# A change to a kernel

A Trainium2 kernel in raw Bass. Each change is traced through the code before it is run; then its result is given, and at the end why.

## The inputs

From the reference program:

~~~python
D_MODEL = 1024
BATCH = 1
SEQ = 256
DEPTH = 2
GRID_W = 64
ROPE_THETA = 10000.0
BLK = 128
N_BRANCH = 4
HEAD_DIM = 64
BRANCH_W = 512
LN_EPS = 1e-5
NEG_INF = -1e30
SWA_HEADS = 8
SWA_KV_HEADS = 2
SWA_WINDOW = 128
MLA_HEADS = 8
MLA_Q_RANK = 384
MLA_KV_RANK = 256
MLA_NOPE = 64
MLA_ROPE = 32
MLA_V = 64
DIFF_HEADS = 4
DIFF_QK = 64
DIFF_V = 128
NAT_HEADS = 8
NAT_KR_MAX = 8
NAT_KC = 16
PEER_HEADS = 8
PEER_NKEYS = 128
PEER_EXPERTS = PEER_NKEYS * PEER_NKEYS
PEER_DKEY = 256
PEER_TOPK = 16
PEER_TOK_BLK = 128
DN_ALPHA = (2 * DEPTH) ** 0.25
DN_BETA = (8 * DEPTH) ** -0.25
IN_WIDTHS = (
    SWA_HEADS * HEAD_DIM, SWA_KV_HEADS * HEAD_DIM, SWA_KV_HEADS * HEAD_DIM,
    MLA_Q_RANK, MLA_KV_RANK, MLA_ROPE,
    DIFF_HEADS * 2 * DIFF_QK, DIFF_HEADS * 2 * DIFF_QK, DIFF_HEADS * DIFF_V,
    NAT_HEADS * HEAD_DIM, NAT_HEADS * HEAD_DIM, NAT_HEADS * HEAD_DIM,
)
IN_SPLITS = tuple(int(v) for v in np.cumsum(IN_WIDTHS)[:-1])
D_IN = int(sum(IN_WIDTHS))
D_FF = 2816
def setup_inputs(seed=0):
    out = dict(first_inputs(seed))
    for name, value in second_inputs(seed + 1).items():
        if name != "x":
            out[name + "_2"] = value
    return out
def setup_inputs(seed=0):
    import zlib
    import numpy as np
    out = dict(_drawn_inputs(seed))
    spreads = {}
    factors = {'ada_b': 4.914,
     'swa_sink': 8.0,
     'mla_q_norm': 8.0,
     'mla_q_up': 7.953,
     'mla_kv_norm': 8.0,
     'mla_kv_up': 3.57,
     'diff_lambda_q1': 8.0,
     'diff_lambda_k1': 8.0,
     'diff_lambda_q2': 8.0,
     'diff_lambda_k2': 8.0,
     'diff_subln': 8.0,
     'nat_rpb': 8.0,
     'w_gate': 2.84,
     'ada_b_2': 3.763,
     'norm_mix_2': 8.0,
     'norm_ffn_2': 6.911,
     'gdn_norm_2': 8.0,
     'pool_scale_2': 2.851,
     'att_q_norm_2': 8.0,
     'att_k_norm_2': 8.0,
     'ffn_conv_b_2': 24.926}
    for name, (base, spread) in spreads.items():
        noise = np.random.default_rng([zlib.crc32(name.encode()), seed]).standard_normal(out[name].shape)
        drawn = base * np.exp(spread * noise) if base else spread * noise
        out[name] = jnp.asarray(drawn.astype(out[name].dtype))
    for name, factor in factors.items():
        out[name] = (out[name] * factor).astype(out[name].dtype)
    return out
~~~

## The kernel

This version passes the check below. Parts that the changes do not touch are left out, as marked.

~~~python
import itertools
import math
from contextlib import ExitStack, contextmanager
import concourse.bass as bass
from concourse import mybir
F32 = mybir.dt.float32
U32 = mybir.dt.uint32
FR = mybir.dt.float32r
ACT = mybir.ActivationFunctionType
ALU = mybir.AluOpType
AX = mybir.AxisListType
REDUCE = bass.bass_isa.ReduceOp
P = 128
# ... lines 14 to 29 left out
EARLY, LATE = 20, 6
NKEYS = 128
class Chain:
    def __init__(self, engine, sem, base=0):
        self.engine, self.sem, self.base, self.n = engine, sem, base, 0
# ... lines 35 to 41 left out
    def sb(self, name, shape, dt=F32):
        return self.stack.enter_context(self.nc.sbuf_tensor(f"{self.name}_{name}", shape, dt))
# ... lines 44 to 49 left out
def runs_of(sems):
# ... lines 51 to 53 left out
    return [range(first, last + 1) for first, last in zip(firsts, lasts)]
# ... lines 55 to 82 left out
        self.memory, self.at = memory, 0
# ... lines 84 to 89 left out
class Parts:
# ... lines 91 to 93 left out
    def write_hi(self, act, at, value):
        return act.activation(self.hi[at], value, ACT.Copy)
    def write_lo(self, dve, at, value):
        return dve.tensor_tensor(self.lo[at], value, self.hi[at].bitcast(F32), ALU.subtract)
# ... lines 98 to 104 left out
class Pieces:
    K = 4
# ... lines 107 to 142 left out
        at = bass.ds(col, self.CW)
# ... lines 144 to 174 left out
class TurnedNorm:
# ... lines 176 to 198 left out
    def turn_rows(self, pe):
        pe.wait_ge(self.row_in, 16)
        pe.transpose(self.ps[:, 0, 0, 0:2 * KD], self.rows[:], self.g.ident[0:2 * KD, 0:2 * KD]).then_inc(self.row_turned, 1)
    def turn(self, pe, b, after_columns=True):
        if after_columns:
            pe.wait_ge(self.cols_done, 1)
        for h in range(2):
            pe.wait_ge(self.u_done[b], h + 1 if b else 1)
            for k in range(h * 4, h * 4 + 4):
                mm = pe.transpose(self.ps[:, b, k], self.u[:, b, k * P:(k + 1) * P], self.g.ident[:])
# ... lines 209 to 241 left out
    def second_rows(self, dve, link):
        dve.wait_ge(self.root_done, 2)
        link(dve.reciprocal(self.rstd[:, 1], self.sd[:, 1]))
        for h in range(2):
# ... lines 246 to 248 left out
            else:
                ins = dve.tensor_scalar(self.u[:, 1, at], self.x[:, 1, at], self.mv[:, 1, 0:1], self.rstd[:, 1],
                                        ALU.subtract, ALU.mult)
# ... lines 252 to 275 left out
def first_norm(nc, name, g, consts, c_all, x_in, ada_w, ada_b, x, uP, memory, ahead):
    WIDE, HK, UNITS = 512, KD // 2, 2 * D // 512
    ON_VECTOR, ON_TENSOR = (0, 1), (2, 3)
    with stage(nc, name) as s:
        c16 = s.sb("c16", [P, 2, KD])
        room = Room(memory[0])
        wide = [Room(memory[1]).tile(KD, WIDE), s.sb("wide", [P, KD, WIDE])[:], room.tile(KD, WIDE), room.tile(KD, WIDE)]
# ... lines 283 to 297 left out
        with nc.Block() as block:
            @block.sync
            def _(sync):
                def load_wide(v, h):
                    at = slice(h * HK, (h + 1) * HK)
                    sync.dma_start(wide[v][:, at], w[:, at, v * WIDE:(v + 1) * WIDE]).then_inc(wide_in[v][h], 16)
# ... lines 304 to 314 left out
            def _(pe):
                def row_products(j, h):
                    v = ON_TENSOR[j]
                    pe.wait_ge(wide_in[v][h], 16)
                    for k in range(h * HK, (h + 1) * HK):
                        mm = pe.matmul(ps_r[0:1, j], g.silu[:, 0, k:k + 1], wide[v][:, k], start=k == 0, stop=k == KD - 1)
# ... lines 321 to 336 left out
                pe.transpose(ps_c[:, 2 * KD:4 * KD], bias[:], g.ident[0:2 * KD, 0:2 * KD]).then_inc(bias_turned, 1)
# ... lines 338 to 350 left out
            def _(act):
                act.dma_start(g.ident[:], consts[0]).then_inc(ident_in, 16)
# ... lines 353 to 359 left out
                for j in range(2):
                    act.wait_ge(row_summed, j + 1)
                    act.activation(row[:, j], ps_r[0:1, j], ACT.Copy).then_inc(row_done, 1)
# ... lines 363 to 367 left out
            def _(dve):
                link = Chain(dve, link_v)
                def add_up(j):
                    v, h = divmod(j, 2)
                    dve.wait_ge(wide_in[v][h], 16)
                    for k in range(h * HK, (h + 1) * HK):
                        scalar = g.silu[:, 0, k:k + 1]
                        if k == 0:
                            link(dve.tensor_scalar(acc[:, v], wide[v][:, k], scalar, None, ALU.mult))
                        else:
                            link(dve.scalar_tensor_tensor(out=acc[:, v], in0=wide[v][:, k], scalar=scalar, in1=acc[:, v],
# ... lines 379 to 402 left out
def turn_in(pe, ps, src, chunks, ident, ready, turned, first=0):
    bank = first
    for b in range(TB):
        pe.wait_ge(ready, b + 1)
        for c0 in range(0, chunks, 4):
            for c in range(c0, min(c0 + 4, chunks)):
                mm = pe.transpose(ps[:, bank, (c - c0) * P:(c - c0 + 1) * P], src[:, b, c * P:(c + 1) * P], ident[:])
            mm.then_inc(turned, 1)
            bank += 1
def turn_out(act, ps, dst, chunk0, chunks, turned, done=None, first=0):
    bank = first
    for b in range(TB):
        for c0 in range(0, chunks, 4):
            n = min(4, chunks - c0)
            act.wait_ge(turned, bank - first + 1)
            ins = act.activation(dst[:, chunk0 + c0:chunk0 + c0 + n, b * P:(b + 1) * P],
                                 ps[:, bank, 0:n * P].rearrange("p (c t) -> p c t", c=n), ACT.Copy)
# ... lines 420 to 434 left out
def project_and_prepare(nc, name, g, xP, pre, proj, scratch, qsw, q_gain, kv_gain, q_up, kv_up, mq, mkv, kcat, rope64, rope32):
    NW, HALVES, CHUNKS = IN_W, 2, len(IN_ORDER)
# ... lines 437 to 440 left out
    with stage(nc, name) as s:
# ... lines 442 to 459 left out
        with nc.Block() as block:
# ... lines 461 to 474 left out
            def _(pe):
# ... lines 476 to 488 left out
                for n in range(CHUNKS):
# ... lines 490 to 499 left out
                    if n == 4:
                        turn_in(pe, ps_h, cn, CH, g.ident, cn_done, turned)
# ... lines 502 to 507 left out
            def _(act):
                def copy_out(n):
                    at = IN_ORDER[n] * NW
                    act.wait_ge(pieces.used, n * HALVES + (HALVES + 2))
                    act.activation(proj[:, :, at:at + NW], ps[:, n % 2, :, 0:NW], ACT.Copy).then_inc(copied, 1)
                def ups_out(b):
                    for bank, (dst, width) in enumerate(((mq, QW), (mq, QW), (mkv, KVW), (mkv, KVW))):
                        h = bank % 2
                        act.wait_ge(mm_done, 4 * b + bank + 1)
                        act.activation(dst[:, b, h * width:(h + 1) * width], ps_h[:, bank, 0:width], ACT.Copy).then_inc(up_done, 1)
# ... lines 518 to 620 left out
def attend(nc, name, g, proj, qsw, mq, mkv, kcat, out, masks, nat_rows, sink_row, lams_rows, lam_init, subln_row, outP, then_load):
# ... lines 622 to 655 left out
    with stage(nc, name) as s:
# ... lines 657 to 667 left out
        qkT = s.sb("qkT", [P, 2, 2, 2 * T])
# ... lines 669 to 698 left out
        with nc.Block() as block:
# ... lines 700 to 724 left out
            def _(pe):
                def turn(i, j):
                    kind, h = STEPS[i]
                    rows = MLA_QK if kind == "mla" else P
                    if j < blocks(kind):
# ... lines 730 to 734 left out
                        for b in range(TB):
                            q, k = sources(kind, h, b)[j]
                            pe.transpose(ps_t[0:rows, b * P:(b + 1) * P], q, g.ident[:])
                            mm = pe.transpose(ps_t[0:rows, T + b * P:T + (b + 1) * P], k, g.ident[:])
                        mm.then_inc(turned, 1)
                def scores(i):
# ... lines 741 to 744 left out
                    for hh in range(2):
                        for b in range(TB):
                            if kind == "mla":
                                q, k = qkT[0:MLA_QK, i % 2, hh, b * P:(b + 1) * P], qkT[0:MLA_QK, i % 2, hh, T:2 * T]
                            else:
                                q = qkT[hh * 64:(hh + 1) * 64, i % 2, 0, b * P:(b + 1) * P]
                                k = qkT[hh * 64:(hh + 1) * 64, i % 2, 0, T:2 * T]
                            mm = pe.matmul(ps_s[:, i % 2, 2 * hh + b], q, k, start=True, stop=True)
                    mm.then_inc(qk_done, 1)
                def turn_probs(i):
# ... lines 755 to 758 left out
                    for t in range(4):
                        for kb in range(TB):
                            mm = pe.transpose(ps_p[:, (2 * t + kb) * P:(2 * t + kb + 1) * P],
                                              prob[:, i % 2, t, kb * P:(kb + 1) * P], g.ident[:])
# ... lines 763 to 775 left out
                def late_turn(i):
# ... lines 777 to 785 left out
                    for c in range(4):
                        mm = pe.transpose(ps_t[:, c * P:(c + 1) * P], out[:, b, at + c * P:at + (c + 1) * P], g.ident[:])
# ... lines 788 to 803 left out
                for b in range(TB):
                    for c in range(4):
                        mm = pe.transpose(ps_s[:, b, :, :].rearrange("p a b -> p (a b)")[:, c * P:(c + 1) * P],
                                          out[:, b, at + c * P:at + (c + 1) * P], g.ident[:])
                    mm.then_inc(final_turned, 1)
            @block.scalar
            def _(act):
                def turn_copy(i):
# ... lines 812 to 815 left out
                    for j in range(blocks(kind)):
                        act.wait_ge(turned, turned_before[i] + j + 1)
                        act.activation(qkT[0:rows, i % 2, j], ps_t[0:rows], ACT.Copy).then_inc(qkT_done, 1)
# ... lines 819 to 835 left out
                def probs_copy(i):
# ... lines 837 to 839 left out
                    act.activation(pT[:, i % 2, HALF:], ps_p[:, HALF:], ACT.Copy).then_inc(pT_act_done, 1)
# ... lines 841 to 867 left out
            def _(dve):
# ... lines 869 to 875 left out
                def lambda_rest():
                    dve.wait_ge(lam_exp, 1)
                    link(dve.tensor_tensor(nlam[:], lexp[:, 1:2], lexp[:, 0:1], ALU.subtract))
                    link(dve.tensor_tensor(nlam[:], nlam[:], linit[:, 0:1], ALU.subtract))
                    link(dve.tensor_scalar(subln[:], subln[:], linit[:, 1:2], None, ALU.mult))
                def maxima(i):
# ... lines 882 to 902 left out
                    else:
                        link(dve.tensor_reduce(mx[:, i % 2], ps_s[:, i % 2], AX.X, ALU.max))
# ... lines 905 to 926 left out
                def norm_diff():
                    dve.wait_ge(out_done, PER_KIND)
                    dout = out[:, :, BR["diff"]:BR["diff"] + 512]
                    for b in range(TB):
                        link(dve.tensor_tensor(dsq, dout[:, b], dout[:, b], ALU.mult))
                        link(dve.tensor_reduce(dss[:, b], dsq.rearrange("p (h e) -> p h e", h=4), AX.X, ALU.add))
# ... lines 933 to 969 left out
class MergeWeights(Ahead):
    NW, PER = 512, 3
# ... lines 972 to 1032 left out
def merge_branches(nc, name, uP, oP, pre, merged, mod, then_load):
    NW, NB = MergeWeights.NW, 4
# ... lines 1035 to 1135 left out
class Residual:
# ... lines 1137 to 1155 left out
        at = slice(h * 512, (h + 1) * 512)
# ... lines 1157 to 1160 left out
        link(dve.scalar_tensor_tensor(out=r, in0=self.x[:, b, at], scalar=DN_ALPHA, in1=r, op0=ALU.mult, op1=ALU.add))
# ... lines 1162 to 1165 left out
    def centre(self, dve, link, b):
        dve.wait_ge(self.rows_in, 16 if self.held else 32)
        link(dve.scalar_tensor_tensor(out=self.r[:, b], in0=self.r[:, b], scalar=self.mv[:, b, 0:1], in1=self.g[:],
                                      op0=ALU.subtract, op1=ALU.mult))
# ... lines 1170 to 1172 left out
        link(dve.scalar_tensor_tensor(out=self.x[:, b], in0=self.r[:, b], scalar=self.sd[:, b], in1=self.b[:],
                                      op0=ALU.mult, op1=ALU.add))
# ... lines 1175 to 1183 left out
        at = slice(h * 512, (h + 1) * 512)
# ... lines 1185 to 1191 left out
def turn_project_norm(nc, name, g, src, pre, x, gate_row, ln_rows, row, gain_cols, uP, uT, ahead, room=None, spare=None, parts_too=True):
    NW, NQ = 512, 4
    with stage(nc, name) as s:
# ... lines 1195 to 1201 left out
        parts = [parts_of(q) for q in range(NQ)]
# ... lines 1203 to 1210 left out
        with nc.Block() as block:
# ... lines 1212 to 1218 left out
            def _(pe):
                for b in range(TB):
                    for h in range(2):
                        for c in range(4 * h, 4 * h + 4):
                            mm = pe.transpose(ps_t[:, b, h, (c - 4 * h) * P:(c - 4 * h + 1) * P], src[:, b, c * P:(c + 1) * P], g.ident[:])
                        mm.then_inc(turned, 1)
                for b in range(TB):
# ... lines 1226 to 1228 left out
                    for q in range(NQ):
# ... lines 1230 to 1240 left out
                stay_awake(pe, y[:, 0, 0:T], g.ident[:], x[:, 0, 0:T], 2)
            @block.scalar
            def _(act):
# ... lines 1244 to 1255 left out
                for q in range(1, NQ):
# ... lines 1257 to 1272 left out
            def _(dve):
# ... lines 1274 to 1290 left out
                for q in range(1, NQ):
# ... lines 1292 to 1313 left out
def choose_and_gate(nc, name, g, uT, uP, pre, keys, slotT, us, kept, table, room, then_load):
    H, K = PEER_H, TOPK
    RING = pre.slots
    GRP, ON_ACT, GROUPS = 4, 2, T // 4
    WIDE, NARROW = 4, 4
# ... lines 1319 to 1322 left out
    with stage(nc, name) as s:
# ... lines 1324 to 1362 left out
        with nc.Block() as block:
# ... lines 1364 to 1379 left out
            def _(pe):
# ... lines 1381 to 1406 left out
                def turn_slots(b):
                    pe.wait_ge(slots_done, b + 1)
                    for j in range(3):
                        mm = pe.transpose(ps[:, b, j * P:(j + 1) * P], slots[:, b, j], g.ident[:])
# ... lines 1411 to 1435 left out
            def _(act):
                def scores_out(n):
# ... lines 1438 to 1440 left out
                    act.activation(scores[:, n % 2], ps_s[:, n % 2, 0:TB * NKEYS].rearrange("p (b n) -> p b n", b=TB),
                                   ACT.Copy).then_inc(sc_done, 1)
# ... lines 1443 to 1448 left out
                def slots_out(b):
                    act.wait_ge(turned, b + 1)
                    act.activation(slotT[:, :, b * P:(b + 1) * P], ps[:, b, 0:3 * P].rearrange("p (c t) -> p c t", c=3),
                                   ACT.Copy).then_inc(slots_kept, 1)
# ... lines 1453 to 1466 left out
                def gates_out(n):
                    act.wait_ge(gates_done, n + 1)
                    act.activation(table[:, :, n * GRP:(n + 1) * GRP], ps_g[:, n % 2].rearrange("p (t i) -> p i t", t=GRP),
                                   ACT.Copy).then_inc(gates_kept, 1)
                for at in u_halves:
                    uP.write_hi(act, at, uT[at]).then_inc(uP_hi, 1)
                for n in range(PEER_G):
# ... lines 1474 to 1476 left out
                    act.activation(qT[:, n % 2], ps_q[:, n % 2, 0:T], ACT.Copy).then_inc(qT_done, 1)
# ... lines 1478 to 1497 left out
            def _(dve):
# ... lines 1499 to 1524 left out
                for b in range(TB):
                    link(dve.tensor_copy(sub_f[:], sub_i[:, b]))
                    pair = sub[:, b].rearrange("p (h two) k -> p h two k", two=2)
                    wide = cand[:, :, 0:WIDE * K].rearrange("p h (i j) -> p h i j", i=WIDE)
                    narrow = cand[:, :, WIDE * K:].rearrange("p h (i j) -> p h i j", j=NARROW)
                    dve.tensor_tensor(wide, pair[:, :, 0, 0:WIDE].unsqueeze(3).to_broadcast([P, H, WIDE, K]),
# ... lines 1531 to 1534 left out
                    dve.tensor_tensor(e[:], top[:], top[:, :, 0:1].to_broadcast([P, H, K]), ALU.subtract).then_inc(shifted, 1)
# ... lines 1536 to 1540 left out
                    link(dve.scalar_tensor_tensor(out=half_f[:, 0], in0=pos_f[:, 2], scalar=float(WIDE * K // NARROW - WIDE), in1=pos_f[:, 1],
                                                  op0=ALU.subtract, op1=ALU.max))
                    link(dve.tensor_scalar(edge[:], half_f[:, 0], float(NARROW), float(WIDE * (K - NARROW)), ALU.mult, ALU.add))
                    link(dve.scalar_tensor_tensor(out=place[:], in0=half_f[:, 0], scalar=float(K), in1=edge[:], op0=ALU.mult, op1=ALU.min))
                    link(dve.tensor_tensor(half_f[:, 1], pos_f[:, 0], place[:], ALU.subtract))
                    fpair = ranked[:].rearrange("p (h two) k -> p h two k", two=2)
                    for j in range(2):
                        dve.tensor_tensor(hit[:, j], fpair[:, :, j].unsqueeze(2).to_broadcast([P, H, K, K]),
                                          half_f[:, j].unsqueeze(3).to_broadcast([P, H, K, K]), ALU.subtract).then_inc(apart, 1)
                    dve.wait_ge(exp_done, b + 1)
                    link(dve.tensor_reduce(tot[:], e[:], AX.X, ALU.add))
# ... lines 1552 to 1554 left out
                    for j in range(2):
                        dve.wait_ge(apart_abs, 2 * b + j + 1)
                        ins = dve.tensor_reduce(slots[:, b, j], hit[:, j].rearrange("p h k m -> p (h k) m"), AX.X, ALU.min)
# ... lines 1558 to 1571 left out
def experts(nc, name, uP, table, kept, sources, pre_v, y, silu, ada, mods, spread, gate_row, gain_row):
# ... lines 1573 to 1578 left out
    with stage(nc, name) as s:
# ... lines 1580 to 1591 left out
        def v_users(n, c):
            last = n - 2 if n < EARLY - 1 else n - 1
            return 0 if last < 0 else 2 * last + c + 1
# ... lines 1595 to 1619 left out
        with nc.Block() as block:
# ... lines 1621 to 1690 left out
            def _(act):
# ... lines 1692 to 1696 left out
                def early(n):
                    act.wait_ge(pre_v.loaded[n % RING], (n // RING + 1) * 16)
                    for c in range(2):
                        act.wait_ge(v_used, 2 + v_users(n, c))
                        act.activation(v_part(n, c)[0], pre_v.tiles[n % RING][0][:, c * 512:(c + 1) * 512], ACT.Copy).then_inc(v_hi, 1)
# ... lines 1702 to 1735 left out
            def _(dve):
# ... lines 1737 to 1741 left out
                def early(n):
# ... lines 1743 to 1746 left out
                    for c in range(2):
                        hi, lo = v_part(n, c)
                        dve.wait_ge(v_hi, n * 2 + (c + 1))
                        dve.tensor_tensor(lo, pre_v.tiles[n % RING][0][:, c * 512:(c + 1) * 512], hi.bitcast(F32), ALU.subtract).then_inc(v_split, 1)
# ... lines 1751 to 1776 left out
def residual_norm_turn(nc, name, g, x, y, kept, gate_row, ln_rows, row, gain_cols, uP, uT, ahead):
    with stage(nc, name) as s:
# ... lines 1779 to 1784 left out
        with nc.Block() as block:
# ... lines 1786 to 1792 left out
            def _(pe):
# ... lines 1794 to 1796 left out
                stay_awake(pe, y[:, 0, 0:T], g.ident[:], x[:, 0, 0:T], 2)
# ... lines 1798 to 1828 left out
GDN_H, GDN_D = 4, 128
NPROB = GDN_H * TB
# ... lines 1831 to 1842 left out
def delta_inputs(nc, name, g, hT, uP, pre, pre_z, small, pool, zp, qkT, vT, rates, spread, out, ahead):
# ... lines 1844 to 1846 left out
    with stage(nc, name) as s:
# ... lines 1848 to 1872 left out
        with nc.Block() as block:
# ... lines 1874 to 1883 left out
            def _(pe):
# ... lines 1885 to 1917 left out
                for b in range(TB):
                    mm = pe.transpose(ps_ba[:, BA_T + b * 8:BA_T + (b + 1) * 8], ba8[:, b * P:(b + 1) * P],
                                      g.ident[0:2 * GDN_H, 0:2 * GDN_H])
# ... lines 1921 to 1951 left out
            def _(act):
                link = Chain(act, link_a)
                def raw_out(n):
# ... lines 1955 to 1957 left out
                    act.activation(raw[:, n % 2, PAD:], ps_x[:, n % 2, 0:T], ACT.Copy).then_inc(raw_done, 1)
# ... lines 1959 to 1973 left out
                act.activation(ba8[:], ps_ba[0:2 * GDN_H, 0:T], ACT.Copy).then_inc(ba_kept, 1)
# ... lines 1975 to 1977 left out
                link(act.activation(ba[:], ps_ba[:, BA_T:BA_T + 16].rearrange("p (b h) -> p b h", b=TB), ACT.Copy))
# ... lines 1979 to 2003 left out
                act.activation(zp[:, :, 512:], ps_z[:], ACT.Copy).then_inc(zpool_kept, 1)
                act.wait_ge(pk_done, 1)
                act.activation(pooled[:], ps_n[:], ACT.Copy).then_inc(pooled_done, 1)
                act.wait_ge(z_done, 4)
                act.activation(zp[:, :, 0:512], ps_x[:], ACT.Copy)
            @block.vector
            def _(dve):
# ... lines 2011 to 2016 left out
                                                       in1=conv[:, n], op0=ALU.mult, op1=ALU.add)
                        if j < PAD - 1:
                            link(ins)
                    ins.then_inc(conv_done, 1)
                def z_lo(i):
                    dve.wait_ge(pre_z.loaded[Z_ORDER[i]], 16)
                    dve.wait_ge(hi_done, i + 1)
                    zw[i % 2].write_lo(dve, slice(None), pre_z.tiles[Z_ORDER[i]][0][:]).then_inc(lo_done, 1)
                def one_over(at):
                    link(dve.reciprocal(sq[:, at], sq[:, at]))
                link(dve.memset(raw[:, :, 0:PAD], 0.0))
                dve.memset(eps[:], RMS_EPS)
                dve.memset(ones[:], 1.0).then_inc(set_up, 1)
                dve.wait_ge(small.loaded, small.all)
                convolve(0)
                convolve(1)
                dve.wait_ge(ba_out, 1)
                link(dve.tensor_tensor(pos[:], ba[:, :, GDN_H:], dtb[:].unsqueeze(1).to_broadcast([P, TB, GDN_H]), ALU.add))
                link(dve.tensor_scalar(absa[:], pos[:], -1.0, None, ALU.mult))
                dve.tensor_tensor(absa[:], absa[:], pos[:], ALU.max).then_inc(a_done, 1)
                link(dve.tensor_scalar(pos[:], pos[:], 0.0, None, ALU.max))
                convolve(2)
                dve.wait_ge(sp_done, 1)
                link(dve.tensor_tensor(pos[:], pos[:], absa[:], ALU.add))
                link(dve.tensor_tensor(decay[:], pos[:], alog[:].unsqueeze(1).to_broadcast([P, TB, GDN_H]), ALU.mult))
                link(dve.tensor_scalar(decay[:], decay[:], -1.0, None, ALU.mult))
                dve.sem_inc(g_done, 1)
                convolve(3)
                dve.tensor_copy(spread[:, 0], rates[:, 0].unsqueeze(2).to_broadcast([P, NPROB, P]))
                convolve(4)
                dve.tensor_copy(spread[:, 1], decay[:].rearrange("p b h -> p (b h)").unsqueeze(2).to_broadcast([P, NPROB, P]))
                convolve(5)
                z_lo(0)
                convolve(6)
                dve.wait_ge(gc_done, 1)
                dve.tensor_copy(rates[:, 1], ps_ba[:, GC:GC + NPROB])
                dve.tensor_scalar(rates[:, 2], ps_ba[:, GC:GC + NPROB], -1.0, None, ALU.mult)
                convolve(7)
                z_lo(1)
                for n in range(8, QKV_TILES):
                    convolve(n)
                dve.wait_ge(root_done, 1)
                one_over(slice(0, 4))
                dve.scalar_tensor_tensor(out=qkT[:, 0:4], in0=sq[:, 0:4], scalar=float(GDN_D) ** -0.5, in1=conv[:, 0:4],
                                         op0=ALU.mult, op1=ALU.mult)
                z_lo(2)
                dve.wait_ge(root_done, 2)
                one_over(slice(4, 6))
                z_lo(3)
                one_over(slice(6, 8))
                dve.tensor_tensor(qkT[:, 4:8], sq[:, 4:8], conv[:, 4:8], ALU.mult)
                dve.wait_ge(pool.loaded, pool.all)
                dve.wait_ge(py_done, 1)
                dve.tensor_tensor(out[:, :, 512:1024], ps_z[:], pool["pscale"][:].unsqueeze(1).to_broadcast([P, TB, 512]), ALU.mult)
def delta_rule(nc, name, g, qkT, vT, rates, spread, rows, zp, pool, out, ahead):
    NQ, LEVELS, HQ = NPROB, 7, NPROB // 2
    with stage(nc, name) as s:
        def wide(n):
            return s.sb(n, [P, NQ, P])
# ... lines 2076 to 2083 stand in the diff
        pA, pB, pC, pD = (s.ps(n, [P, NQ, P]) for n in ("pA", "pB", "pC", "pD"))
        osb, osq = M1, M2
        tA, tB, tC, tD = s.sem("tA"), s.sem("tB"), s.sem("tC"), s.sem("tD")
        fA, fB, fC, fD = s.sem("fA"), s.sem("fB"), s.sem("fC"), s.sem("fD")
        link_v, link_a = s.sem("link_v"), s.sem("link_a")
        ein_done, ET_done, LT_done, L_done = s.sem("ein_done"), s.sem("ET_done"), s.sem("LT_done"), s.sem("L_done")
        cols_done, eg_done, masked = s.sem("cols_done"), s.sem("eg_done"), s.sem("masked")
        X_done, XT_done, sides_done, it_done = s.sem("X_done"), s.sem("XT_done"), s.sem("sides_done"), s.sem("it_done")
        S_done, w_done, vn_done, o_done = s.sem("S_done"), s.sem("w_done"), s.sem("vn_done"), s.sem("o_done")
        osq_done, oss_done, oroot_done = s.sem("osq_done"), s.sem("oss_done"), s.sem("oroot_done")
# ... lines 2094 to 2101 stand in the diff
            return 3 + 2 * (j - 1) + (h + 1)
        def level_tD(j, h):
            return 2 + 2 * (j - 1) + (h + 1)
        def bc(col):
            return col.unsqueeze(2).to_broadcast([P, col.shape[1], P])
        def all_of(m, n):
            return m.unsqueeze(1).to_broadcast([P, n, P])
        with nc.Block() as block:
            @block.sync
            def _(sync):
                for first in ahead:
                    first(sync)
            @block.tensor
            def _(pe):
                def half_of(h):
                    return range(h * HQ, (h + 1) * HQ)
                pe.wait_ge(rows.loaded, rows.all)
                for p, c, h in probs:
                    mm = pe.matmul(pC[:, p], spread[:, 1, p], tri_sb[:], start=True, stop=True)
                mm.then_inc(tC, 1)
                for p, c, h in probs:
                    mm = pe.matmul(pD[:, p], spread[:, 0, p], g.ident[:], start=True, stop=True)
                mm.then_inc(tD, 1)
                for p, c, h in probs:
                    k = qkT[:, 4 + h, c * P:(c + 1) * P]
                    mm = pe.matmul(pA[:, p], k, k, start=True, stop=True)
                mm.then_inc(tA, 1)
                for p, c, h in probs:
                    mm = pe.transpose(pB[:, p], vT[:, h, c * P:(c + 1) * P], g.ident[:])
                mm.then_inc(tB, 1)
                pe.wait_ge(fD, 1)
                for p, c, h in probs:
                    mm = pe.transpose(pD[:, p], qkT[:, 4 + h, c * P:(c + 1) * P], g.ident[:])
                mm.then_inc(tD, 1)
                pe.wait_ge(fC, 3)
                for h in range(2):
                    pe.wait_ge(LT_done, h + 1)
# ... lines 2139 to 2180 stand in the diff
                        mm = pe.matmul(pA[:, p], XT[:, p], vtok[:, p], start=True, stop=True)
                    mm.then_inc(tA, 1)
                for h in range(GDN_H):
                    mm = pe.matmul(pB[:, GDN_H + h], ktok[:, GDN_H + h], XT[:, GDN_H + h], start=True, stop=True)
                mm.then_inc(tB, 1)
                pe.wait_ge(vn_done, 1)
                pe.wait_ge(it_done, 1)
                for h in range(GDN_H):
                    mm = pe.matmul(pC[:, h], kdec[:, h], vtok[:, h], start=True, stop=True)
                mm.then_inc(tC, 1)
                for h in range(GDN_H):
                    mm = pe.matmul(pB[:, h], IT[:, h], vtok[:, h], start=True, stop=True)
                mm.then_inc(o_done, 1)
                pe.wait_ge(S_done, 1)
                pe.wait_ge(w_done, 1)
                for h in range(GDN_H):
                    mm = pe.matmul(pD[:, h], wT[:, h], S1[:, h], start=True, stop=True)
                mm.then_inc(tD, 1)
                pe.wait_ge(vn_done, 3)
                for h in range(GDN_H):
                    pe.matmul(pB[:, GDN_H + h], qg[:, h], S1[:, h], start=True, stop=False)
                    mm = pe.matmul(pB[:, GDN_H + h], IT[:, GDN_H + h], vtok[:, GDN_H + h], start=False, stop=True)
                mm.then_inc(o_done, 1)
# ... lines 2204 to 2217 stand in the diff
            @block.scalar
            def _(act):
                link = Chain(act, link_a)
                for h, at in enumerate(halves):
                    act.wait_ge(ein_done, h + 1)
                    for p in range(at.start, at.stop):
                        ins = act.activation(ET[:, p], ET[:, p], ACT.Exp, bias=rates[:, 2, p:p + 1])
                    ins.then_inc(ET_done, 1)
                act.wait_ge(fC, 2)
                act.activation(qg[:], pC[:, GDN_H:], ACT.Exp).then_inc(fC, 1)
                act.wait_ge(tB, 1)
                act.activation(vtok[:], pB[:], ACT.Copy).then_inc(fB, 2)
                act.wait_ge(cols_done, 1)
                act.activation(kds[:], kds[:], ACT.Exp)
                act.activation(egc[:], rates[:, 1], ACT.Exp).then_inc(eg_done, 1)
# ... lines 2233 to 2247 stand in the diff
                act.activation(wT[:], pB[:, GDN_H:], ACT.Copy).then_inc(w_done, 1)
                act.wait_ge(tC, level_tC(LEVELS - 2, 1) + 2)
                act.activation(S1[:], pC[:, 0:GDN_H], ACT.Copy).then_inc(S_done, 1)
                for h, at in enumerate(halves):
                    act.wait_ge(o_done, h + 1)
                    act.activation(osq[:, at], pB[:, at], ACT.Square).then_inc(osq_done, 1)
                    act.wait_ge(oss_done, h + 1)
                    act.activation(oss[:, at], oss[:, at], ACT.Sqrt).then_inc(oroot_done, 1)
            @block.vector
            def _(dve):
                link = Chain(dve, link_v)
                dve.wait_ge(rows.loaded, rows.all)
                dve.wait_ge(tC, 1)
                for at in halves:
                    dve.tensor_tensor(ET[:, at], pC[:, at], all_of(mask[:, 0], HQ), ALU.subtract).then_inc(ein_done, 1)
                link(dve.tensor_copy(glast[:], pC[:, :, P - 1:P].rearrange("p q a -> p (q a)")))
                dve.sem_inc(fC, 2)
                dve.tensor_tensor(kds[:], glast[:], rates[:, 1], ALU.subtract).then_inc(cols_done, 1)
                dve.wait_ge(tD, 1)
                dve.tensor_copy(brep[:], pD[:]).then_inc(fD, 1)
                dve.wait_ge(fD, 1)
                dve.wait_ge(tA, 1)
                for h, at in enumerate(halves):
                    dve.wait_ge(ET_done, h + 1)
                    link(dve.tensor_tensor(LT[:, at], pA[:, at], ET[:, at], ALU.mult))
# ... lines 2273 to 2297 stand in the diff
                        dve.wait_ge(eg_done, 1)
                        dve.wait_ge(fD, 2)
                        link(dve.tensor_tensor(begc[:], egc[:], rates[:, 0], ALU.mult))
                        dve.tensor_tensor(kdec[:], ktok[:, 0:GDN_H], bc(kds[:, 0:GDN_H]), ALU.mult).then_inc(sides_done, 1)
                    elif j == 2:
                        dve.wait_ge(fB, 2)
                        dve.tensor_tensor(vtok[:], vtok[:], bc(rates[:, 0]), ALU.mult).then_inc(sides_done, 1)
                    elif j == 3:
                        dve.tensor_tensor(ktok[:, GDN_H:], ktok[:, GDN_H:], bc(begc[:, GDN_H:]), ALU.mult).then_inc(sides_done, 1)
# ... lines 2307 to 2314 stand in the diff
                dve.tensor_tensor(vtok[:, GDN_H:], vtok[:, GDN_H:], pD[:, 0:GDN_H], ALU.subtract).then_inc(vn_done, 1)
                for h, at in enumerate(halves):
                    dve.wait_ge(o_done, h + 1)
                    dve.wait_ge(osq_done, h + 1)
                    link(dve.tensor_reduce(oss[:, at], osq[:, at], AX.X, ALU.add))
                    dve.tensor_scalar(oss[:, at], oss[:, at], 1.0 / GDN_D, RMS_EPS, ALU.mult, ALU.add).then_inc(oss_done, 1)
                dve.wait_ge(zg_done, 1)
                for h, at in enumerate(halves):
                    dve.wait_ge(oroot_done, h + 1)
                    link(dve.reciprocal(oss[:, at], oss[:, at]))
                    link(dve.tensor_tensor(osb[:, at], pB[:, at], bc(oss[:, at]), ALU.mult))
                    dve.tensor_tensor(out[:, h, 0:512].rearrange("p (q e) -> p q e", q=GDN_H), osb[:, at], zs[:, at], ALU.mult)
ATT_G, ATT_H, ATT_D = 3, 8, 128
SPAN = 3 * P
def project_qkv(nc, name, xP, pre, dst, ss, squares):
    NW, HALVES = 512, 2
    CHUNKS = 3 * ATT_G * D // NW
    HEADS = NW // P
    NORMED = [n for n in range(CHUNKS) if n % 6 < 4]
    with stage(nc, name) as s:
        pieces = Pieces(s, pre, "piece", NW)
        ps = s.ps("ps", [P, 2, TB, NW])
        copied, squared, summed, link_v = s.sem("copied"), s.sem("squared"), s.sem("summed"), s.sem("link_v")
        mean_done, root_done = s.sem("mean_done"), s.sem("root_done")
        flat = ss[:].rearrange("p b g h -> p (b g h)")
        with nc.Block() as block:
            @block.sync
            def _(sync):
                for q in range(pre.slots, CHUNKS * HALVES):
                    sync.wait_ge(pieces.split, q - (pre.slots - 1))
                    pre.load(sync, divmod(q, HALVES), q % pre.slots, pre.sources)
            @block.tensor
            def _(pe):
                pe.sem_inc(pieces.used, 2)
                stay_awake(pe, ps[:, 1, 0, 0:T], xP.hi[:, 0, 0:P], xP.hi[:, 0], 20)
                for n in range(CHUNKS):
                    if n >= 2:
                        pe.wait_ge(copied, n - 1)
                        pe.wait_ge(squared, sum(1 for m in NORMED if m <= n - 2))
                    for h in range(HALVES):
                        pe.wait_ge(pieces.split, n * HALVES + (h + 1))
                        for b in range(TB):
                            for k in range(Pieces.K):
                                kk = h * Pieces.K + k
                                mm = split_matmul(pe, ps[:, n % 2, b], xP, (slice(None), kk, slice(b * P, (b + 1) * P)),
                                                  pieces.parts[h], (slice(None), k), kk == 0, kk == KD - 1)
                        mm.then_inc(pieces.used, 1)
            @block.scalar
            def _(act):
                def out_and_square(n):
                    act.wait_ge(pieces.used, n * HALVES + (HALVES + 2))
                    act.activation(dst[:, :, n * NW:(n + 1) * NW], ps[:, n % 2], ACT.Copy).then_inc(copied, 1)
                    if n in NORMED:
                        j = NORMED.index(n)
                        if j >= 2:
                            act.wait_ge(summed, j - 1)
                        act.activation(squares[:, j % 2].rearrange("p (b c) -> p b c", b=TB), ps[:, n % 2], ACT.Square).then_inc(squared, 1)
                for n in range(CHUNKS):
                    for h in range(HALVES):
# ... lines 2374 to 2382 left out
            def _(dve):
                link = Chain(dve, link_v)
                def add_squares(n):
# ... lines 2386 to 2388 left out
                    dve.tensor_reduce(ss[:, :, gr, head:head + HEADS], squares[:, j % 2].rearrange("p (b h e) -> p b h e", b=TB, e=P),
                                      AX.X, ALU.add).then_inc(summed, 1)
# ... lines 2391 to 2409 left out
def dilated_attention(nc, name, g, proj, ss, q_norm, k_norm, bias_d, slope_row, out, ahead):
# ... lines 2411 to 2413 left out
    with stage(nc, name) as s:
# ... lines 2415 to 2419 left out
        qkT = s.sb("qkT", [P, 2, ATT_G, 2 * T])
# ... lines 2421 to 2443 left out
        with nc.Block() as block:
# ... lines 2445 to 2460 left out
            def _(pe):
                def turn(i, gr):
# ... lines 2463 to 2465 left out
                    for b in range(TB):
                        pe.transpose(ps_t[:, b * P:(b + 1) * P], proj[:, b, qcol(gr, i):qcol(gr, i) + P], g.ident[:])
                        mm = pe.transpose(ps_t[:, T + b * P:T + (b + 1) * P], proj[:, b, kcol(gr, i):kcol(gr, i) + P], g.ident[:])
                    mm.then_inc(turned, 1)
                def scores(i):
# ... lines 2471 to 2473 left out
                    for gr in range(ATT_G):
                        pe.matmul(ps_s[:, gr, 0:P], qkT[:, i % 2, gr, 0:P], qkT[:, i % 2, gr, T:T + P], start=True, stop=True)
                        mm = pe.matmul(ps_s[:, gr, P:SPAN], qkT[:, i % 2, gr, P:T], qkT[:, i % 2, gr, T:2 * T], start=True, stop=True)
                    mm.then_inc(qk_done, 1)
                def turn_probs(i):
# ... lines 2479 to 2481 left out
                    for gr in range(ATT_G):
                        for j in range(3):
                            mm = pe.transpose(ps_p[:, 3 * gr + j], prob[:, i % 2, gr, j * P:(j + 1) * P], g.ident[:])
# ... lines 2485 to 2509 left out
            def _(act):
                act.wait_ge(gain_done, 1)
                for i in range(NS + EXPS):
                    if i < NS:
                        if i >= 2:
                            act.wait_ge(qk_done, i - 1)
                        for gr in range(ATT_G):
                            act.wait_ge(turned, ATT_G * i + gr + 1)
                            act.activation(qkT[:, i % 2, gr, 0:T], ps_t[:, 0:T], ACT.Copy)
                            act.activation(qkT[:, i % 2, gr, T:2 * T], ps_t[:, T:2 * T], ACT.Copy, scale=kgain[:]).then_inc(qkT_done, 1)
# ... lines 2520 to 2564 left out
FF_TILES, FF_TAPS = 22, 3
def conv_ffn(nc, name, g, hP, pre, pre_d, taps_d, bias_d, x, gate_row, following=None):
# ... lines 2567 to 2571 left out
    with stage(nc, name) as s:
# ... lines 2573 to 2612 left out
        with nc.Block() as block:
# ... lines 2614 to 2634 left out
            def _(pe):
# ... lines 2636 to 2645 left out
                def add_down(n, slot, loads):
                    first, last = (isinstance(n, int) and n == at for at in (0, FF_TILES - 1))
                    pe.wait_ge(hid_split, n + 3)
                    for c in range(2):
                        pe.wait_ge(down_split, n * 2 + (c + 1))
                        for b in range(TB):
                            mm = split_matmul(pe, y[:, b, c * HALF:(c + 1) * HALF], hidP[slot % 2],
                                              (ALL, slice(b * P, (b + 1) * P)), downP[c], ALL, first, last, skip=True)
                        mm.then_inc(down_used, 1)
                schedule(pe, [(project_up, 0), (add_down, 2)])
                if norm:
# ... lines 2657 to 2659 left out
                    stay_awake(pe, y[:, 0, 0:T], g.ident[:], x[:, 0, 0:T], 2)
            @block.scalar
            def _(act):
# ... lines 2663 to 2682 left out
                def copy_raw(n, slot, loads):
                    act.wait_ge(up_used, n * 2 + 3)
                    act.wait_ge(cv_done, n + 1)
                    act.activation(raw[:, slot % 2, PAD:], ps_u[:, 0, slot % 2, 0:T], ACT.Copy).then_inc(raw_done, 1)
# ... lines 2687 to 2828 left out
def even_mixer(nc, g, a, x, uP, start, gate_row, following):
    with ExitStack() as stack:
        out = stack.enter_context(nc.sbuf_tensor("even_out", [P, TB, D], F32))
        out_w = out_weights(nc, stack, "even_proj", a["ev_w_out_2"][0])
        with ExitStack() as inner:
# ... lines 2834 to 2836 left out
            qkT = tile("qkT", [P, 2 * GDN_H, T])
# ... lines 2838 to 2840 left out
            rows = Rows(nc, inner, "delta_rows", {"tri": ([P, P], a["k_tri"]), "mask": ([P, 15, P], a["k_gdn"]),
# ... lines 2842 to 2844 left out
            with ExitStack() as early:
# ... lines 2846 to 2853 left out
                delta_inputs(nc, "delta_in", g, uT, uP, qkv, pre, small, pool, zp, qkT, vT, rates, spread, out, [rows.first])
            delta_rule(nc, "delta", g, qkT, vT, rates, spread, rows, zp, pool, out, [out_w.first])
# ... lines 2856 to 2868 left out
def two_blocks(nc, a, out):
# ... lines 2870 to 2872 left out
    with ExitStack() as stack:
        def sb(name, shape):
            return stack.enter_context(nc.sbuf_tensor(name, shape, F32))
        g.ident = sb("ident", [P, P])
# ... lines 2877 to 2975 left out
def laid_out(v):
# ... lines 2977 to 2992 left out
    wide = np.zeros(rpb.shape[:2] + (7, 127), rpb.dtype)
    wide[..., 48:79] = rpb[:, :, 4:11]
    o["nat_rpb"] = np.stack([wide[..., 63 - j:127 - j] for j in range(64)], axis=3)
# ... lines 2996 to 3019 left out
~~~

## The check

Each version is built for the chip and then run in the instruction-level simulator with its race detector on. The run must end, and the outputs must be finite and agree with the reference within bounds. A version can fail by a data race, a semaphore race, a deadlock, NaN or inf, wrong values, a read of memory that it has not written, or a refusal by the build. The simulator fills memory that was never written with NaN and refuses most reads of bytes that still belong to an earlier tile.

## Change 1, to the kernel above

~~~diff
--- before.py
+++ after.py
@@ -2076,8 +2076,8 @@
         s.sems += [rows.loaded, pool.loaded]
         tri_sb, mask, gain = rows["tri"], rows["mask"], rows["gain"]
         ktok, vtok, ET, brep, LT, L, IT = (wide(n) for n in ("ktok", "vtok", "ET", "brep", "LT", "L", "IT"))
-        X, XT, M1, M2, zs = (wide(n) for n in ("X", "XT", "M1", "M2", "zs"))
-        C, CT = s.sb("C", [P, 2, NQ, P]), s.sb("CT", [P, 2, NQ, P])
+        X, XT, M1, M2, zs, CT = (wide(n) for n in ("X", "XT", "M1", "M2", "zs", "CT"))
+        C = s.sb("C", [P, 2, NQ, P])
         wT, S1, qg, kdec = (s.sb(n, [P, GDN_H, P]) for n in ("wT", "S1", "qg", "kdec"))
         glast, kds, egc, begc = (s.sb(n, [P, NQ]) for n in ("glast", "kds", "egc", "begc"))
         oss = s.sb("oss", [P, NQ])
@@ -2094,8 +2094,6 @@
         z_done, zg_done = s.sem("z_done"), s.sem("zg_done")
         probs = [(c * GDN_H + h, c, h) for c in range(TB) for h in range(GDN_H)]
         halves = [slice(0, HQ), slice(HQ, NQ)]
-        def level_tA(j, h):
-            return 1 + 2 * (j - 1) + (h + 1)
         def level_tB(j, h):
             return 1 + 2 * (j - 1) + (h + 1)
         def level_tC(j, h):
@@ -2139,42 +2137,41 @@
                     for p in half_of(h):
                         mm = pe.transpose(pC[:, p], LT[:, p], g.ident[:])
                     mm.then_inc(tC, 1)
+                def turn_inverse(j, h):
+                    pe.wait_ge(XT_done, 2 * j + (h + 1))
+                    if j >= 2:
+                        pe.wait_ge(X_done, 2 * (j - 1) + (h + 1))
+                    for p in half_of(h):
+                        mm = pe.transpose(pC[:, p], XT[:, p], g.ident[:])
+                    mm.then_inc(tC, 1)
                 for j in range(1, LEVELS):
                     last = j == LEVELS - 1
+                    pe.wait_ge(masked, j)
+                    if j == 2:
+                        pe.wait_ge(L_done, 1)
+                        pe.wait_ge(masked, 2)
                     for h in range(2):
-                        if not last:
-                            pe.wait_ge(masked, 2 * j - 1)
-                            pe.wait_ge(X_done, 2 * (j - 1) + (h + 1))
-                            pe.wait_ge(fA, 2 if j == 1 else 2 + 2 * (j - 2) + (h + 1))
-                            for p in half_of(h):
-                                mm = pe.matmul(pA[:, p], CT[:, j % 2, p], X[:, p], start=True, stop=True)
-                            mm.then_inc(tA, 1)
-                        pe.wait_ge(masked, 2 * j - 1 if last else 2 * j)
                         pe.wait_ge(XT_done, 2 * (j - 1) + (h + 1))
                         pe.wait_ge(fB, 2 if j == 1 else 2 + 2 * (j - 2) + (h + 1))
                         for p in half_of(h):
                             mm = pe.matmul(pB[:, p], C[:, j % 2, p], XT[:, p], start=True, stop=True)
                         mm.then_inc(tB, 1)
+                        if j >= 2:
+                            turn_inverse(j - 1, h)
                     if j == 1:
-                        pe.wait_ge(L_done, 1)
                         pe.wait_ge(fD, 2)
-                    if last:
-                        pe.wait_ge(X_done, 2 * j)
-                        for p, c, h in probs:
-                            mm = pe.matmul(pC[:, p], qkT[:, 4 + h, c * P:(c + 1) * P], qkT[:, h, c * P:(c + 1) * P], start=True, stop=True)
-                        mm.then_inc(tC, 1)
                     for h in range(2):
-                        if not last:
-                            pe.wait_ge(fA, 2 + 2 * (j - 1) + (h + 1))
-                            for p in half_of(h):
-                                mm = pe.matmul(pC[:, p], XT[:, p], M1[:, p], start=True, stop=True)
-                            mm.then_inc(tC, 1)
+                        pe.wait_ge(X_done, 2 * (j - 1) + (h + 1))
                         pe.wait_ge(fB, 2 + 2 * (j - 1) + (h + 1))
                         for p in half_of(h):
                             mm = pe.matmul(pD[:, p], X[:, p], M2[:, p], start=True, stop=True)
                         mm.then_inc(tD, 1)
+                    if last:
+                        for p, c, h in probs:
+                            mm = pe.matmul(pC[:, p], qkT[:, 4 + h, c * P:(c + 1) * P], qkT[:, h, c * P:(c + 1) * P], start=True, stop=True)
+                        mm.then_inc(tC, 1)
                 pe.wait_ge(sides_done, 4)
-                pe.wait_ge(fA, 2 + 2 * (LEVELS - 2))
+                pe.wait_ge(fA, 2)
                 for h in range(2):
                     pe.wait_ge(XT_done, 2 * (LEVELS - 1) + (h + 1))
                     for p in half_of(h):
@@ -2204,14 +2201,12 @@
             @block.gpsimd
             def _(gps):
                 gps.wait_ge(L_done, 1)
-                gps.wait_ge(masked, 2)
+                gps.wait_ge(masked, 1)
                 gps.wait_ge(X_done, 2)
                 gps.wait_ge(XT_done, 2)
                 for j in range(2, LEVELS):
                     if j >= 3:
                         gps.wait_ge(tB, level_tB(j - 2, 1))
-                    if j < LEVELS - 1:
-                        gps.tensor_tensor(CT[:, j % 2], LT[:], all_of(mask[:, 1 + j], NQ), ALU.mult).then_inc(masked, 1)
                     gps.tensor_tensor(C[:, j % 2], L[:], all_of(mask[:, 1 + LEVELS + j], NQ), ALU.mult).then_inc(masked, 1)
                 gps.wait_ge(z_done, 1)
                 gps.tensor_tensor(zs[:], zs[:], all_of(gain[:], NQ), ALU.mult).then_inc(zg_done, 1)
@@ -2233,15 +2228,15 @@
                 act.wait_ge(tD, 2)
                 act.activation(ktok[:], pD[:], ACT.Copy).then_inc(fD, 1)
                 act.wait_ge(tC, 3)
-                act.wait_ge(masked, 2)
+                act.wait_ge(X_done, 2)
                 act.activation(L[:], pC[:], ACT.Copy).then_inc(L_done, 1)
                 for j in range(1, LEVELS):
                     for h, at in enumerate(halves):
-                        if j < LEVELS - 1:
-                            act.wait_ge(tA, level_tA(j, h))
-                            act.activation(M1[:, at], pA[:, at], ACT.Copy).then_inc(fA, 1)
                         act.wait_ge(tB, level_tB(j, h))
                         act.activation(M2[:, at], pB[:, at], ACT.Copy).then_inc(fB, 1)
+                        if j >= 2:
+                            act.wait_ge(tC, level_tC(j - 1, h))
+                            act.activation(X[:, at], pC[:, at], ACT.Copy).then_inc(X_done, 1)
                     if j == 3:
                         act.activation(zs[:].rearrange("p (b h) e -> p b (h e)", b=TB), zp[:, :, 0:512], ACT.Silu).then_inc(z_done, 1)
                 act.wait_ge(tB, level_tB(LEVELS - 1, 1) + 1)
@@ -2273,25 +2268,15 @@
                     dve.sem_inc(fA, 1)
                     dve.tensor_tensor(LT[:, at], LT[:, at], brep[:, at], ALU.mult).then_inc(LT_done, 1)
                 dve.wait_ge(LT_done, 2)
-                link(dve.tensor_tensor(CT[:, 0], LT[:], all_of(mask[:, 1], NQ), ALU.mult))
-                dve.tensor_tensor(XT[:], all_of(g.ident[:], NQ), CT[:, 0], ALU.subtract).then_inc(XT_done, 2)
+                link(dve.tensor_tensor(CT[:], LT[:], all_of(mask[:, 1], NQ), ALU.mult))
+                dve.tensor_tensor(XT[:], all_of(g.ident[:], NQ), CT[:], ALU.subtract).then_inc(XT_done, 2)
                 dve.wait_ge(tC, 3)
+                dve.tensor_tensor(C[:, 1], pC[:], all_of(mask[:, 2 + LEVELS], NQ), ALU.mult).then_inc(masked, 1)
                 link(dve.tensor_tensor(C[:, 0], pC[:], all_of(mask[:, 1 + LEVELS], NQ), ALU.mult))
                 dve.tensor_tensor(X[:], all_of(g.ident[:], NQ), C[:, 0], ALU.subtract).then_inc(X_done, 2)
-                dve.tensor_tensor(CT[:, 1], LT[:], all_of(mask[:, 2], NQ), ALU.mult).then_inc(masked, 1)
-                dve.tensor_tensor(C[:, 1], pC[:], all_of(mask[:, 2 + LEVELS], NQ), ALU.mult).then_inc(masked, 1)
-                dve.wait_ge(masked, 2)
                 for j in range(1, LEVELS):
-                    last = j == LEVELS - 1
-                    if last:
-                        dve.wait_ge(tC, level_tC(LEVELS - 2, 1) + 1)
-                        dve.tensor_tensor(IT[:], pC[:], ET[:], ALU.mult).then_inc(it_done, 1)
                     for h, at in enumerate(halves):
                         dve.wait_ge(tD, level_tD(j, h))
-                        if not last:
-                            dve.wait_ge(tC, level_tC(j, h))
-                            dve.wait_ge(X_done, 2 * (j - 1) + (h + 1))
-                            dve.tensor_tensor(X[:, at], X[:, at], pC[:, at], ALU.subtract).then_inc(X_done, 1)
                         dve.wait_ge(XT_done, 2 * (j - 1) + (h + 1))
                         dve.tensor_tensor(XT[:, at], XT[:, at], pD[:, at], ALU.subtract).then_inc(XT_done, 1)
                     if j == 1:
@@ -2307,8 +2292,10 @@
                     elif j == 4:
                         dve.wait_ge(fC, 3)
                         dve.tensor_tensor(qg[:], qg[:], qkT[:, 0:GDN_H, P:], ALU.mult).then_inc(sides_done, 1)
+                dve.wait_ge(tC, level_tC(LEVELS - 2, 1) + 1)
+                dve.tensor_tensor(IT[:], pC[:], ET[:], ALU.mult).then_inc(it_done, 1)
                 for h, at in enumerate(halves):
-                    dve.wait_ge(tA, level_tA(LEVELS - 2, 1) + (h + 1))
+                    dve.wait_ge(tA, 1 + (h + 1))
                     dve.tensor_copy(vtok[:, at], pA[:, at]).then_inc(vn_done, 1)
                 dve.wait_ge(tD, level_tD(LEVELS - 1, 1) + 1)
                 dve.wait_ge(vn_done, 2)
~~~

### Trace

1. Hunks in order.
- Allocation: `CT` goes from `[P, 2, NQ, P]` to `[P, NQ, P]`; `C` stays double.
- `level_tA` is deleted.
- Tensor queue: the `pA`/`M1` and `XT`·`M1` products go. `turn_inverse` transposes `XT` into `pC`. The `masked`, `L_done`, `X_done` and `fA` waits change, and the score products move after the last `pD` products.
- Gpsimd: `CT` products go; `masked` threshold is 1.
- Scalar: the `L` copy waits on `X_done`; `M1` copies become `X` copies from `pC` for j >= 2.
- Vector: `CT[:]` single; `C[:, 1]` moves before `C[:, 0]`; `X` updates go.
- Vector tail: `IT` moves after the loop; `vtok` waits on `tA` 2 and 3.

2. Algebra. The old level computed X - X·C·X and XT - XT·CT·XT separately. The new one keeps `pB = C^T·XT`, `M2`, `pD = X^T·M2` and the `XT` subtraction, and takes X from `pe.transpose(pC[:, p], XT[:, p], g.ident[:])`. X and XT are transposes of each other, so this X is the same quantity. Level 6 needs X after level 5, which `turn_inverse(5, h)` supplies in trip j=6. After level 6 only `XT` is read (`pA` and `pB` products). The values agree up to rounding.

3. `tC` by hand. Spread products give 1 and the LT transposes 3. Trips j=2..6 call turns 1..5, two increments each: turn 1 gives 4 and 5, turn 3 gives 8 and 9, turn 5 gives 12 and 13. `level_tC(j, h) = 3 + 2*(j-1) + (h+1)` gives 4 for (1,0) and 13 for (5,1). The scores give 14, matching the `IT` wait `level_tC(5,1) + 1`. The `kdec` products give 15, matching the `S1` wait.

4. `X_done`. Vector adds 2 at the start. Scalar trip j copies X of level j-1, reaching 2(j-1)+(h+1): trip 2 gives 3 and 4, trip 6 gives 11 and 12. The tensor queue's `X_done` wait before `pD` asks 1, 2 at j=1, 3, 4 at j=2 and 11, 12 at j=6. Could increments from two engines meet one wait in either order? Scalar passes `act.wait_ge(X_done, 2)` before `L` and adds only later, so the order is fixed.

5. `masked`. Vector's `C[:, 1]` gives 1. Gpsimd waits for 1, then trips 2..6 give 2..6. The tensor wait `masked >= j` therefore means exactly C of level j. Slot reuse: gpsimd's j=2 write of `C[:, 0]` follows `X_done` 2, so the initial X has read the old contents. At j=3 it waits `level_tB(1,1)` = 3, the end of the products reading `C[:, 1]`; at j=6, `level_tB(4,1)` = 9. `L` is covered by `gps.wait_ge(L_done, 1)`.

6. Does anything overwrite `pC` while it is being read? Vector reads it for `C[:, 1]` then `C[:, 0]`. The latter is linked before X, and the Trainium skill (TensorE page) says Vector is strict FIFO. Thus `X_done` 2 stands behind both reads, and scalar's `L` read follows it, so those two engines do not share the bank at once. Turn (1,0) comes after `pe.wait_ge(L_done, 1)` and after trip 1's `X_done` 2. Turn (2,0) waits `X_done` 3, the scalar copy out of turn (1,0); turn (5,1) waits 10, the copy of turn (4,1). Scores come after `X_done` 12. The `kdec` products come after `it_done`. Every hand-over is guarded.

7. Banks. Each of the four PSUM tensors has 8 x 128 fp32 = 4096 bytes per partition, two 2 KiB banks, eight in all. A half is 512 fp32, one bank, so tensor work on half 1 beside scalar's read of half 0 uses separate banks.

8. Hazards on `X`. Scalar overwrites half h in trip j after `tC` of turn (j-1,h). The last readers, `pD` products of level j-1, were issued before that turn. By the TensorE page matmuls complete in program order, so the turn's increment covers them. Vector's initial write is behind `X_done` 2. The next `pD` read waits for the copy.

9. Hazards on `XT`. Turn (j,h) waits `XT_done` 2j+(h+1), exactly what vector reaches after level j half h: 3 for (1,0), 12 for (5,1). Vector's next write of that half waits `level_tD(j+1, h)`. Both halves' `pB` products and turns are issued before the first `pD` group of that trip, so they have completed. The `pD` overwrite at level j follows `XT_done` 2(j-1)+(h+1), the previous subtraction; at j=1 it follows `fD` 2.

10. `M2` and `pB`. Scalar M2 (j,h) follows `tB`, issued after level j-1's `pD` products, so `M2` is free. `pB` waits `fB` 2 at j=1, then 3, 4 at j=2, and 11, 12 at j=6, the previous copies. The `pD` products wait `fB` 3, 4 at j=1 and 13, 14 at j=6, the current ones. The trailing `pB` product brings `tB` to 14 for `wT`.

11. Cycle? Tensor trip 2: pB(0), turn(0), pB(1), turn(1), pD. Scalar trip 2: M2(0), X(0), M2(1), X(1). pB(1) needs only `XT_done` 4 and `fB` 4, both from trip 1. Turn(1,·) has no `X_done` wait. In trip 3, turn (2,0) needs X_done 3 from trip 2. Early on, scalar needs `X_done` 2, vector needs `tC` 3, and tensor produces that before any level. Scalar's `vtok` copy comes before `L`, so `fB` 2 at j=1 is free of the new wait. No cycle appears.

12. Vector tail. `IT` waits `tC` 14; tensor reaches it without asking for any later vector work. The sides increments precede `IT`, satisfying `sides_done` 4. `tA` is 1 after k·k, then 2 and 3 from the final products; the waits ask `1 + (h + 1)` = 2, 3. `fA` gets two `sem_inc` calls, each behind a linked `pA` read, so `pe.wait_ge(fA, 2)` both suffices and can be met.

13. Leftovers. `osb, osq = M1, M2`: `M1` is first written by the output multiply and then read, so no unwritten bytes are read. `CT[:]` is linked before XT reads it. Masks: level 1 uses index 9 and level 6 uses 14, within 15. The scalar copy PSUM to SBUF in fp32 is legal, no gpsimd operand is in PSUM, and SBUF use shrinks by 4 KiB per partition. No printed line still names `level_tA`, or `last` on the vector queue.

14. Forecast: every count matches and all moved reads keep a guard. The riskiest new access is scalar's `X` copy, in place of vector's update, against tensor reads of `X` and the reuse of `pC`. It is closed by the `tC` wait with in-order matmul completion, and by `pe.wait_ge(X_done, 2 * (j - 1) + (h + 1))`. A pass is expected.

Verdict before the run: it passes the check (chance of passing: 93 in 100).

### Result

The version passed the check. It also gave the right result on a Trainium2 chip.

## Why change 1 passed

A near version failed with a data race:

~~~text
PsumBankConflict: PSUM bank conflict (core 0): Activation READ(delta_pC) and the earlier DVE READ(delta_pC) both use PSUM bank 4, partitions 0-31, and nothing orders them: the earlier instruction is DVE instruction #4134 and engine Activation is only synchronized with DVE instructions through #4133.
Prior Instruction I-22162 : DVE TensorTensor out=[dt.float32@delta_C_set:[[2048, 128], [1, 1024]]] in=[dt.float32@delta_pC_set:[[1024, 128], [1, 1024]], dt.float32@delta_rows_mask_set+1024:[[1920, 128], [0, 8], [1, 128]]] op=AluOpType.mult  update:S[delta_link_v]++1
[cut]
~~~

From that version to this one:

~~~diff
--- before.py
+++ after.py
@@ -2229,5 +2229,5 @@
                 act.activation(ktok[:], pD[:], ACT.Copy).then_inc(fD, 1)
                 act.wait_ge(tC, 3)
-                act.wait_ge(masked, 1)
+                act.wait_ge(X_done, 2)
                 act.activation(L[:], pC[:], ACT.Copy).then_inc(L_done, 1)
                 for j in range(1, LEVELS):
~~~

The easiest place to break is scalar's `L` read of `pC`, `act.activation(L[:], pC[:], ACT.Copy)`. Before the change it waited for `masked` 2, and the second of those increments sat on the `C[:, 1]` product itself, issued after the `C[:, 0]` product, so the wait covered both of vector's reads of `pC`. The change moves `C[:, 1]`, which now carries the only early `masked` increment, ahead of `C[:, 0]`. So `masked` 1 leaves the `C[:, 0]` read open.

The near version waited exactly there. Its message names DVE #4134, a multiply from `delta_pC` by `delta_rows_mask_set+1024`. That offset is mask index 8, `mask[:, 1 + LEVELS]`, so it is the `C[:, 0]` product. Activation was synchronized only through #4133, likely the `C[:, 1]` product, whose `masked` increment the wait met. Two reads conflict here: the message reports READ against READ on bank 4, and the Trainium skill's PSUM page counts reads against reads by two engines in one bank and quadrant as a collision.

`act.wait_ge(X_done, 2)` closes it. That increment sits on the `X` subtraction, issued after both products and after the `link` on `C[:, 0]`, which it reads. The tensor queue's later writes to `pC`, up to the scores, wait for `L_done`, then for the `X_done` counts of scalar's copies.

The trace in hindsight. The forecast was right. Step 6 decided it: it puts `X_done` 2 behind both vector reads of `pC` and scalar's `L` read behind that, which is the pair of engines in the near version's message. Step 14 ranks scalar's later `X` copies as the riskiest access, while the near run broke at the `L` read. Step 6 rests partly on `link`, whose class body is left out; that `C[:, 0]` has finished before the subtraction could not be read in full, and the simulator pass agrees with it. The pass also fits steps 3 to 5 and 11, where the counts meet and no cycle appears.

To carry over. When a change reorders two PSUM reads on one engine and one of them carries the semaphore, check that another engine's wait on that bank is met only after the last read, even if both engines only read.
